# A change to a kernel

A Trainium2 kernel in raw Bass. Each change is traced through the code before it is run; then its result is given, and at the end why.

## The inputs

From the reference program:

~~~python
D_MODEL = 2048
BATCH = 1
SEQ = 256
DEPTH = 1
S5_WIDTH = D_MODEL // 2
S5_GROUP = 16
S5_GROUPS = S5_WIDTH // S5_GROUP
S5_STATE = 64
S5_DT_MIN = 0.001
S5_DT_MAX = 0.1
DN_HEADS = 8
DN_DK = 128
DN_DV = 128
DN_QK_WIDTH = DN_HEADS * DN_DK
DN_V_WIDTH = DN_HEADS * DN_DV
DN_CONV = 4
DN_CHUNK = 64
DN_DT_MIN = 0.001
DN_DT_MAX = 0.1
FFN_DIM = 5632
FFN_CONV = 3
NORM_EPS = 1e-6
OFF_U = S5_WIDTH
OFF_QKV = OFF_U + 2 * DN_QK_WIDTH + DN_V_WIDTH
OFF_Z = OFF_QKV + DN_V_WIDTH
OFF_BETA = OFF_Z + DN_HEADS
OFF_ALPHA = OFF_BETA + DN_HEADS
OFF_GS = OFF_ALPHA + D_MODEL
N_IN = OFF_GS + D_MODEL
SPLITS = [OFF_U, OFF_QKV, OFF_Z, OFF_BETA, OFF_ALPHA, OFF_GS]
GRID_W = 64
CTX_LEN = 256
D_MIX = D_MODEL
D_ATTN = D_MIX // 2
D_RWKV = D_MIX - D_ATTN
HEAD_DIM = 64
N_HEADS_A = D_ATTN // HEAD_DIM
N_KV_HEADS = 4
GQA_GROUP = N_HEADS_A // N_KV_HEADS
WINDOW = 128
BLOCK = 128
BAND = BLOCK + 2 * WINDOW
ROPE_BASE = 10000.0
RWKV_HEAD = 64
N_HEADS_R = D_RWKV // RWKV_HEAD
def setup_inputs(seed=0):
    out = dict(first_inputs(seed))
    for name, value in second_inputs(seed + 1).items():
        if name != "x":
            out[name + "_2"] = value
    return out
def setup_inputs(seed=0):
    import zlib
    import numpy as np
    out = dict(_drawn_inputs(seed))
    spreads = {}
    factors = {'mix_norm_w': 4.271,
     's5_log_dt': 38.352,
     's5_a_re': 64.0,
     's5_a_im': 38.128,
     's5_b_re': 52.584,
     's5_b_im': 54.912,
     's5_c_re': 53.32,
     's5_c_im': 53.736,
     'dn_norm_w': 8.0,
     'ffn_norm_w': 3.855,
     'final_norm_w': 2.742,
     'ada_b_2': 2.781,
     'norm1_g_2': 5.249,
     'norm2_g_2': 26.113,
     'attn_sink_2': 8.0,
     'w_up_2': 13.557,
     'k_k_2': 200.0,
     'k_a_2': 5.173,
     'lnx_g_2': 172.43,
     'lnx_b_2': 200.0,
     'w0_2': 3.664}
    for name, (base, spread) in spreads.items():
        noise = np.random.default_rng([zlib.crc32(name.encode()), seed]).standard_normal(out[name].shape)
        drawn = base * np.exp(spread * noise) if base else spread * noise
        out[name] = jnp.asarray(drawn.astype(out[name].dtype))
    for name, factor in factors.items():
        out[name] = (out[name] * factor).astype(out[name].dtype)
    return out
~~~

## The kernel

This version passes the check below. Parts that the changes do not touch are left out, as marked.

~~~python
import concourse.bass as bass
from concourse import mybir
from contextlib import ExitStack, contextmanager
import numpy as np
F32 = mybir.dt.float32
F32R = mybir.dt.float32r
U32 = mybir.dt.uint32
ALU = mybir.AluOpType
ACT = mybir.ActivationFunctionType
AX = mybir.AxisListType
ds = bass.ds
P = 128
# ... lines 13 to 28 left out
DECAY = float(np.float32(np.exp(-0.5)))
# ... lines 30 to 33 left out
    def did(self, name):
        assert self.names[self.k % len(self.names)] == name, (self.names[self.k % len(self.names)], name)
        self.k += 1
        return self.sem
    def at(self, i, name):
        return self.sem, i * len(self.names) + (self.names.index(name) + 1)
    def before(self, i, bodies=1):
# ... lines 41 to 55 left out
PARAMS = [("mix_norm", 16), ("ffn_norm", 16), ("final_norm", 16), ("a_re", 32), ("a_im", 32),
          ("log_dt", 32), ("s5_d", 8), ("conv", 96), ("dn_norm", 1), ("a_log", 1), ("dt_bias", 1),
          ("ffn_conv", 264), ("ada_b", 96), ("norm1", 16), ("norm2", 16), ("final2", 16),
          ("sink", 16), ("ts_prev", 28), ("ts_next", 28), ("w0", 16), ("a0", 16), ("k_k", 8),
# ... lines 60 to 65 left out
def program(nc, d):
    ctx = ExitStack()
    with ctx:
# ... lines 69 to 73 left out
        def steps(name, names):
            return Steps(sem(name), names.split())
# ... lines 76 to 166 left out
        na = steps("na", "sq0 sq1 sq2 sq3 sqrt")
        nv = steps("nv", "var rec h0 h1 h2 h")
        np_ = steps("np_", "sum")
        sa = steps("split_act", "hi0 hi1 hi2 hi3")
        sv = steps("split_dve", "lo0 lo1 lo2 lo3")
# ... lines 172 to 181 left out
        def split_hi(act, rnd, k, width=PW):
# ... lines 183 to 187 left out
            act.activation(w_hi[:, k % 4, 0:width], raw[:, k // 2, (k % 2) * PW:(k % 2) * PW + width],
                           ACT.Copy).then_inc(hi_ready, 1)
# ... lines 190 to 253 left out
        def split_act(act, m, out_hi, n, shift=None):
            for q in range(4):
                act.wait_ge(*nv.at(n, ("h0", "h1", "h2", "h")[q]))
                if shift is None:
                    act.activation(out_hi[:, 4 * q:4 * q + 4, :], hf[:, 4 * q:4 * q + 4, :], ACT.Copy)\
# ... lines 259 to 283 left out
        def b4(n):
            return quarters(pa[n])
        ada_landed = [sem(f"ada_landed{n}") for n in range(4)]
        ada_used, ada_copied, ada_cols, cv_in = sem("ada_used"), sem("ada_copied"), sem("ada_cols"), sem("cv_in")
        cva = steps("cva", "silu")
        q_names = " ".join
        s5_in, s5_ct_in, io_in, mask_in = sem("s5_in"), sem("s5_ct_in"), sem("io_in"), sem("mask_in")
        s5ca = steps("s5_coef_act", "dt mag sin half")
        s5cv = steps("s5_coef_dve", "p1 p2 done")
        s5v = steps("s5_v", q_names(
# ... lines 294 to 296 left out
        s5a = steps("s5_a", q_names(["u"] + [f"sp_{q} sn_{q} hs_{q} sq_{q} cos_{q}" for q in range(4)] + ["gelu"]))
        s5p = steps("s5_p", q_names([f"bu_{q}" if q == 0 else f"bu_{q} y_{q - 1}" for q in range(4)] + ["y_3"]))
        l2a = steps("l2_a", "sq sqrt")
        l2v = steps("l2_v", "eps rec mul")
        l2p = steps("l2_p", "sum")
        rwa = steps("rows_act", "beta exp ln ea egc kdec cols")
        rwv = steps("rows_dve", "neg g gc kdec")
        rwp = steps("rows_pe", "cols")
        dna = steps("dn_a", q_names(["k v q e1 bv"] + [f"vn{c}" for c in range(NCH)] + ["sq sqrt"]))
        dnv = steps("dn_v", q_names(
            ["sel df kb el qg kg kd em at aqm aq init"] + [f"ur{c} st{c}" for c in range(NCH)]
            + ["var rec o1 o2"]))
        dnp = steps("dn_p", q_names(
            ["gc eg be kt kk kq vt"] + [f"ks{c} vn{c} o{c} st{c}" for c in range(NCH)] + ["sum"]))
# ... lines 311 to 313 left out
        glu_v = steps("glu_v", "out")
        mrg_v, mrg_a, mrg_lo = steps("mrg_v", "sum"), sem("mrg_hi"), sem("mrg_lo")
# ... lines 316 to 360 left out
        def ada_act(act, block, m):
            act.wait_ge(ada_used, block * 4 + 4)
            act.wait_ge(ada_cols, block)
            act.activation(ada_row[0:2], po[m][0:2, :], ACT.Copy).then_inc(ada_copied, 1)
# ... lines 365 to 369 left out
        def s5_coef_act(act):
            act.activation(s_w[:, 0, :], pcol("log_dt", 0, 32), ACT.Exp).then_inc(s5ca.did("dt"), 1)
            act.wait_ge(*s5cv.at(0, "p1"))
            act.activation(s_w[:, 2, :], s_w[:, 1, :], ACT.Exp).then_inc(s5ca.did("mag"), 1)
            act.wait_ge(*s5cv.at(0, "p2"))
            act.activation(s_w[:, 6, :], s_w[:, 3, :], ACT.Sin).then_inc(s5ca.did("sin"), 1)
            act.activation(s_w[:, 7, :], s_w[:, 3, :], ACT.Sin, scale=0.5).then_inc(s5ca.did("half"), 1)
# ... lines 377 to 416 left out
        def s5_act(act):
            with act.Fori(0, 8) as i:
# ... lines 419 to 421 left out
                act.activation(s_u[:], u[:, ds(i, 1), :], ACT.Copy).then_inc(s5a.did("u"), 1)
                for q in range(4):
# ... lines 424 to 426 left out
                    act.activation(s_sin[:, b, 0, :], s_fr[:, b, :], ACT.Sin, scale=2 * PI_IN)\
                       .then_inc(s5a.did(f"sp_{q}"), 1)
                    act.activation(s_sin[:, b, 1, :], s_fr[:, b, :], ACT.Sin, scale=-2 * PI_IN)\
                       .then_inc(s5a.did(f"sn_{q}"), 1)
                    act.wait_ge(*(s5a.at(i, f"cos_{q - 1}") if q else s5a.before(i)))
                    act.activation(s_hs[:], s_fr[:, b, :], ACT.Sin, scale=PI_IN).then_inc(s5a.did(f"hs_{q}"), 1)
# ... lines 433 to 435 left out
                    act.activation(s_cos[:, b, :], s_hs[:], ACT.Copy, scale=-2.0, bias=1.0)\
# ... lines 437 to 542 left out
        def unit_dve(dve, n, base_t, scale):
            with dve.Fori(0, 4) as i:
                j = i + 4 * n
                dve.wait_ge(*l2p.at(j, "sum"))
                dve.tensor_scalar(d_rn[:], pa[0][:].rearrange("p (a t) -> p a t", a=2), EPS, scale,
# ... lines 548 to 554 left out
        def rows_act(act):
            act.activation(d_rows[H8, 2, :], graw[H8, 0, :], ACT.Sigmoid).then_inc(rwa.did("beta"), 1)
            act.wait_ge(*rwv.at(0, "neg"))
            act.activation(d_g[H8, 1, :], d_g[H8, 1, :], ACT.Exp).then_inc(rwa.did("exp"), 1)
            act.wait_ge(*rwa.at(0, "exp"))
            act.activation(d_g[H8, 1, :], d_g[H8, 1, :], ACT.Ln, bias=1.0).then_inc(rwa.did("ln"), 1)
            act.activation(d_el[H8, 0, 0:1], pcol("a_log")[H8], ACT.Exp).then_inc(rwa.did("ea"), 1)
            act.wait_ge(*rwv.at(0, "gc"))
            act.activation(d_rows[H8, 1, :], d_rows[H8, 0, :], ACT.Exp).then_inc(rwa.did("egc"), 1)
            act.wait_ge(*rwv.at(0, "kdec"))
            act.activation(d_g[H8, 0, :], d_g[H8, 0, :], ACT.Exp).then_inc(rwa.did("kdec"), 1)
            act.wait_ge(*rwp.at(0, "cols"))
            act.activation(d_cols[:], pa[0][:, 0:48].rearrange("p (a b c) -> p a b c", a=2, b=3), ACT.Copy)\
               .then_inc(rwa.did("cols"), 1)
        def rows_dve(dve, link):
            g0, g1 = d_g[H8, 0, :], d_g[H8, 1, :]
            link(dve.tensor_scalar(g0, graw[H8, 1, :], pcol("dt_bias")[H8], None, ALU.add))
            link(dve.tensor_scalar(g1, g0, -1.0, None, ALU.mult))
            dve.tensor_tensor(g1, g1, g0, ALU.min).then_inc(rwv.did("neg"), 1)
            dve.wait_ge(*rwa.at(0, "ea"))
            link(dve.scalar_tensor_tensor(g1, g0, 0.0, g1, ALU.max, ALU.add))
# ... lines 576 to 583 left out
            dve.tensor_tensor(g0.rearrange("p (c t) -> p c t", t=C), gcc[:, :, C - 1:C].broadcast_to([HEADS, NCH, C]),
# ... lines 585 to 649 left out
        def dn_act(act):
            with act.Fori(0, 4) as i:
                act.wait_ge(*dnv.before(i))
                settle(act)
                act.activation(d_k[:], qkv[:, ds(i * 2 + 8, 2), :], ACT.Copy).then_inc(dna.did("k"), 1)
                act.activation(d_v[:], qkv[:, ds(i * 2 + 16, 2), :], ACT.Copy).then_inc(dna.did("v"), 1)
                act.activation(d_q[:], qkv[:, ds(i * 2, 2), :], ACT.Copy).then_inc(dna.did("q"), 1)
                act.wait_ge(*dnv.at(i, "df"))
                act.activation(d_e1[:], d_e1[:], ACT.Exp).then_inc(dna.did("e1"), 1)
                act.wait_ge(*dnp.at(i, "vt"))
                settle(act)
                for a in range(2):
                    for t in range(2):
                        m = a * 2 + t
                        last = act.activation(d_bv[:, m, :], pa[3][:, m * P:m * P + P], ACT.Copy,
                                              scale=d_cols[:, t, 1, ds(i * 2 + a, 1)])
                last.then_inc(dna.did("bv"), 1)
                for c in range(NCH):
                    _, r = tok(c)
                    act.wait_ge(*dnp.at(i, f"vn{c}"))
                    act.activation(d_vn[r], pa[1][r, 0:2 * P].rearrange("p (a n) -> p a n", a=2), ACT.Copy)\
# ... lines 671 to 677 left out
        def dn_dve(dve):
            def b2(n):
                return pa[n][:].rearrange("p (a t) -> p a t", a=2)
            with dve.Fori(0, 4) as i:
# ... lines 682 to 700 left out
                dve.wait_ge(*dnp.at(i, "kt"))
# ... lines 702 to 711 left out
                dve.tensor_tensor(i_a[:], b4(0), i_a[:], ALU.mult).then_inc(dnv.did("at"), 1)
# ... lines 713 to 715 left out
                dve.tensor_tensor(d_at[:], b4(2), d_at[:], ALU.mult).then_inc(dnv.did("aq"), 1)
# ... lines 717 to 742 left out
        def dn_pe(pe):
# ... lines 744 to 748 left out
            with pe.Fori(0, 4) as i:
# ... lines 750 to 755 left out
                each(lambda a, t, m, s: pe.transpose(pa[3][:, m], d_k[:, a, s], ident[:]), "kt")
# ... lines 757 to 761 left out
                each(lambda a, t, m, s: pe.transpose(pa[3][:, m], d_v[:, a, s], ident[:]), "vt")
# ... lines 763 to 782 left out
                    for a in range(2):
                        o = slice(a * T + c * C, a * T + c * C + C)
                        pe.matmul(pa[2][:, o], d_s[:, a, :], d_qg[:, a, cols], start=True, stop=False)
                        mm = pe.matmul(pa[2][:, o], d_vn[r, a, :], d_at[r, 2 * a + t, r], start=False, stop=True)
                    mm.then_inc(dnp.did(f"o{c}"), 1)
                    for a in range(2):
                        mm = pe.matmul(pa[3][:, a * P:a * P + P], d_kd[r, 2 * a + t, :], d_vn[r, a, :], start=True, stop=True)
                    mm.then_inc(dnp.did(f"st{c}"), 1)
                    ada_chunk_dn(pe, i, c)
                pe.wait_ge(*dna.at(i, "sq"))
                pe.matmul(pa[0][:], ones[:], d_qg[:], start=True, stop=True).then_inc(dnp.did("sum"), 1)
                ada_columns(pe, i + ADA_DN)
        xc = sb("xc", [KD, T], A0 + 32)
        hc_hi = sb("hc_hi", [KD, T], A0, F32R)
        hc_lo = sb("hc_lo", [KD, T], A0 + 16, F32R)
        T2 = 2 * T
        zkv = sb("zkv", [16, T2], A0 + 32)
        zk, zv = zkv[:, 0:8, :], zkv[:, 8:16, :]
        zl = sb("zl", [2, T2], A0 + 64)
        kv = sb("kv", [4, T2], A0 + 68)
        zg = sb("zg", [2, T], A0 + 76)
        zr = sb("zr", [8, T], A0)
        q = sb("q", [8, T], A0 + 8)
        ts0 = sb("ts0", [28], A0 + 78)
        t_cos = sb("t_cos", [T], H0)
        t_sin = sb("t_sin", [T], H0 + 1)
        t_perm = sb("t_perm", [P], H0 + 2)
        t_rot = sb("t_rot", [T], H0 + 2.5)
        t_q = sb("t_q", [T], H0 + 3.5)
        t_s = sb("t_s", [4, T2], H0 + 4.5)
        t_v = sb("t_v", [4, T], H0 + 12.5)
        t_band = sb("t_band", [2, T2], H0 + 16.5)
        t_pt = sb("t_pt", [4, 4, P], H0 + 20.5)
        t_dg = sb("t_dg", [4, P], H0 + 28.5)
        t_st = sb("t_st", [4, 4], H0 + 30.5)
        def pair(name, shape, offset, size):
            return [sb(f"{name}{e}", shape, offset + e * size) for e in range(2)]
        k_s, k_a = pair("k_s", [T2], H0, 2), pair("k_a", [T2], H0 + 4, 2)
        k_kd = sb("k_kd", [T2], H0 + 8)
        k_cs = sb("k_cs", [T2], H0 + 10)
        k_gi = sb("k_gi", [T2], H0 + 12)
        k_gp = sb("k_gp", [T2], H0 + 14)
        j_a, j_t = pair("j_a", [4, P], H0, 2), pair("j_t", [4, P], H0 + 4, 2)
        j_tt, j_p = pair("j_tt", [4, P], H0 + 8, 2), pair("j_p", [4, P], H0 + 12, 2)
        k_kk = sb("k_kk", [T2], H0 + 16)
        k_vt = sb("k_vt", [4, P], H0 + 18)
        k_g, k_bh, k_kh = (pair(n, [T2], H0 + o, 2) for n, o in (("k_g", 20), ("k_bh", 24), ("k_kh", 28)))
        R2, R3, R4, RAW = A0 + 16, A0 + 68, A0 + 78.25, 32
        k_ah = pair("k_ah", [T2], R2, 2)
        k_rh = pair("k_rh", [T], R2 + 4, 1)
        k_nv = pair("k_nv", [2, P], R2 + 6, 1)
        k_ur, k_u, k_S, k_st = (pair(n, [P], R2 + o, 0.5)
                                for n, o in (("k_ur", 8), ("k_u", 9), ("k_S", 10), ("k_st", 11)))
        k_y = sb("k_y", [T], R2 + 12)
        k_x = sb("k_x", [T], R2 + 13)
        k_bo = sb("k_bo", [T], R2 + 14)
        k_ln = sb("k_ln", [T], R2 + 15)
        k_masks = sb("k_masks", [10, P], R3)
        k_bd = sb("k_bd", [P], R3 + 5)
        k_w = sb("k_w", [4, P], R3 + 5.5)
        k_rst = sb("k_rst", [T2], R4)
        k_nt = pair("k_nt", [4, P], R4 + 2.75, 2)
        k_nrm = sb("k_nrm", [T2], R4 + 6.75)
        k_bt, k_kt, k_ab, k_ak = (pair(n, [4, P], RAW + o, 2)
                                  for n, o in (("k_bt", 0), ("k_kt", 4), ("k_ab", 8), ("k_ak", 12)))
        o_hi = sb("o_hi", [KD, T], H0, F32R)
        o_lo = sb("o_lo", [KD, T], H0 + 16, F32R)
        def order(e):
            return range(NCH) if e == 0 else range(NCH - 1, -1, -1)
        xc_in = sem("xc_in")
        mix_set = sem("mix_set")
        att_in, rwk_in = sem("att_in"), sem("rwk_in")
        k_up_in, k_gate_in = sem("k_up_in"), sem("k_gate_in")
        rop = steps("rope_pe", "rot")
        rov = steps("rope_dve", "sin cos add")
        vtp, vta = sem("att_v_pe"), sem("att_v_act")
        ata = steps("att_act", "q p0 p1 p2 p3 e t0 t1 t2 t3 o")
        atv = steps("att_dve", "s0 s1 s2 s3 m0 m1 m2 m3 c n d den r g0 g1 g2 g3")
        atp = steps("att_pe", "s0 s1 s2 s3 t0 t1 t2 t3 o")
        low_a = sem("low_act")
# ... lines 863 to 870 stand in the diff
                    + " ".join(f"cs{e} sm{e} t{e} kd{e} b0{e} b1{e} kh{e} ah{e} bo{e}" for e in range(2))
                    + " bo2 kq sq "
                    + " ".join((" ".join(f"im{e}{x} nt{e}{x}" + (f" ab{e}{x} ak{e}{x}" if x == "l" else "")
                                         for e in range(2))) + (" init eps " if x == "c" else " ")
                               + turns_of(x, [["ur{e}{x}{c}"], ["sa{e}{x}{c}", "sb{e}{x}{c}"]], "part{s}" if x == "c" else "")
                               + (" kk rh0 rh1" if x == "c" else "") for x in "cl")
                    + " y1 yc eps2 rec2 n1 n2 bv add out")
        rkp = steps("rk_p", "s0 a0 s1 a1 vt bt0 kt0 bt1 kt1 "
                    + " ".join(f"head0{x} head1{x} "
                               + " ".join(f"im{e}{x} nt{e}{x}" + (f" ab{e}{x} ak{e}{x}" if x == "l" else "")
                                          for e in range(2)) + f" nv0{x} nv1{x} " + ("sum " if x == "c" else "")
                               + turns_of(x, [["ks{e}{x}{c}"], ["u{e}{x}{c}"],
                                              (["y{e}{x}{c}"] if x == "l" else []) + ["st{e}{x}{c}"]])
                               for x in "cl")
                    + " mean gate bonus var")
        k0a, k0v, k0p = steps("k0_act", "sqrt"), steps("k0_dve", "kq sq eps rec kk"), steps("k0_pe", "sum")
        bank = (pa, po)
        jinv = [(sem(f"jinv_pe{e}"), sem(f"jinv_dve{e}"), (j_a[e][:], j_t[e][:], j_tt[e][:], j_p[e][:]), bank[e],
                 "tt" if e == 0 else "t") for e in range(2)]
        def mix_scales(dve, link, row, scale, g):
            link(dve.scalar_tensor_tensor(nscale[:, row, :], scale, 1.0, pcol(g, 0, KD), ALU.add, ALU.mult))
        def project2(pe):
            def piece(rnd, k, o, half, wide, turn):
                tiles = [(s, half * 8 + s) for s in range(8)]
                if not wide:
                    return products(pe, rnd, k, tiles, o % 4, h_hi, h_lo, half == 0, half == 1, turn)
                if turn is not None:
                    pe.wait_ge(free[o % 4], turn)
                pe.wait_ge(lo_ready, rnd * 8 + k + 1)
                for n, (s, t) in enumerate(tiles):
                    hi, lo = (w[:, k % 4, s * P:s * P + P] for w in (w_hi, w_lo))
                    for w, ctx_in, lat_in, last in ((lo, hc_hi, h_hi, False), (hi, hc_lo, h_lo, False),
                                                    (hi, hc_hi, h_hi, True)):
                        first = half == 0 and n == 0 and w is lo
                        end = half == 1 and n == 7 and last
                        pe.matmul(po[o % 4][:, 0:T], w, ctx_in[:, t, :], start=first, stop=False,
                                  skip_group_check=True)
                        mm = pe.matmul(po[o % 4][:, T:T2], w, lat_in[:, t, :], start=False, stop=end,
                                       skip_group_check=True)
                return mm
            def part(rounds, r_off, wide):
                with pe.Fori(0, rounds) as i:
                    for k in range(8):
                        turn = i + (TURN0["w_in2"] + r_off) if k % 2 == 0 else None
                        piece(i + (ROUND0["w_in2"] + r_off), k, k // 2, k % 2, wide(k // 2), turn).then_inc(used, 1)
            part(5, 0, lambda o: True)
            part(1, 5, lambda o: o < 2)
            part(4, 6, lambda o: False)
        def shifted(dve, out, src, n, wide, at, inc):
            if wide:
                out, src = (v.rearrange("p (s t) -> p s t", s=2) for v in (out, src))
                a, b = (slice(None), slice(1, T)), (slice(None), slice(0, T - 1))
            else:
                a, b = (slice(1, T),), (slice(0, T - 1),)
            P0 = (slice(None),)
            dve.tensor_scalar(out, src, ts0[:, n], None, ALU.mult).then_inc(shift_sum, 1)
            dve.wait_ge(shift_sum, at + 1)
            dve.scalar_tensor_tensor(out[P0 + a], src[P0 + b], par[:, ds_of(COL["ts_prev"], n)], out[P0 + a],
                                     ALU.mult, ALU.add).then_inc(shift_sum, 1)
            dve.wait_ge(shift_sum, at + 2)
            dve.scalar_tensor_tensor(out[P0 + b], src[P0 + a], par[:, ds_of(COL["ts_next"], n)], out[P0 + b],
                                     ALU.mult, ALU.add).then_inc(inc, 1)
        shift_sum = sem("shift_sum")
        def ds_of(col, n):
            return ds(n.start + col, 1) if not isinstance(n, slice) else slice(col + n.start, col + n.start + 1)
        def rope_pe(pe, n0, tile, count):
            for j in range(count):
                pe.wait_ge(*rov.before(n0 + j))
                pe.matmul(pa[0][:, 0:T], t_perm[:], tile(j), start=True, stop=True).then_inc(rop.did("rot"), 1)
        def rope_dve(dve, n0, tile, count):
            for j in range(count):
                n = n0 + j
                dve.wait_ge(*rop.at(n, "rot"))
                dve.tensor_tensor(t_rot[:], pa[0][:, 0:T], t_sin[:], ALU.mult).then_inc(rov.did("sin"), 1)
                dve.tensor_tensor(tile(j), tile(j), t_cos[:], ALU.mult).then_inc(rov.did("cos"), 1)
                dve.wait_ge(*rov.at(n, "cos"))
                dve.tensor_tensor(tile(j), tile(j), t_rot[:], ALU.add).then_inc(rov.did("add"), 1)
                dve.wait_ge(*rov.at(n, "add"))
        def att_v_pe(pe):
            for j in range(2):
# ... lines 951 to 955 left out
        def att_v_act(act):
            for j in range(2):
                act.wait_ge(vtp, j + 1)
                act.activation(t_v[:, :, j * P:j * P + P], pa[1][:].rearrange("p (n c) -> p n c", n=4), ACT.Copy)\
# ... lines 960 to 984 left out
        def att_act(act, g):
            with act.Fori(0, 4) as i:
# ... lines 987 to 989 left out
                act.activation(t_q[:], q[:, ds(b, 1), :], ACT.Copy).then_inc(ata.did("q"), 1)
                act.wait_ge(*atv.at(b, "n"))
                for n in range(4):
                    act.activation(t_s[:, n, :], t_s[:, n, :], ACT.Exp, bias=t_st[:, 1, n:n + 1], scale=0.125,
                                   accum_out=t_st[:, 2, n:n + 1]).then_inc(ata.did(f"p{n}"), 1)
                act.wait_ge(*atv.at(b, "d"))
                act.activation(t_st[:, 3, :], t_st[:, 3, :], ACT.Exp).then_inc(ata.did("e"), 1)
                for n in range(4):
                    act.wait_ge(*atp.at(b, f"t{n}"))
                    act.activation(t_pt[:, n], quarters(po[n]), ACT.Copy).then_inc(ata.did(f"t{n}"), 1)
                act.wait_ge(*atp.at(b, "o"))
                settle(act)
                act.activation(q[:, ds(b, 1), :], po[0][:, 0:T], ACT.Copy).then_inc(ata.did("o"), 1)
# ... lines 1003 to 1027 left out
        def ffn_up_act(act, phase, f, round_act):
            def body(i, rnd, k):
# ... lines 1030 to 1037 left out
                if k % 4 == 3:
                    act.wait_ge(ff_prod, j + (KF * f + 1))
                    settle(act)
                    act.activation(f_hi[:, ds(j, 1), :], conv_v[:], ACT.Copy).then_inc(ff_hi, 1)
            round_act(act, phase, 22, body)
        def ffn_up_dve(dve, phase, f, round_dve, conv):
            def body(i, rnd, k):
                o, j = k // 2, i * 2 + k // 4
                w = lambda n: par[:, ds(i * 4 + (COL["ffn_conv"] + 88 * n + o), 1)]
                at = i * 8 + (CONV0 + 2 * o)
                if k % 4 == 1 and f == 0:
                    dve.wait_ge(used, rnd * 8 + k + 1)
                    conv(dve, conv_a[:], o, w, 3, at).then_inc(free[o], 1)
                if k % 4 == 3:
                    dve.wait_ge(used, rnd * 8 + k + 1)
                    if f == 0:
                        conv(dve, conv_v[:], o, w, 3, at).then_inc(free[o], 1)
                        dve.wait_ge(*freed(phase, i, 4, o))
                        dve.wait_ge(ff_silu, j + 1)
                        dve.tensor_tensor(conv_v[:], conv_v[:], conv_a[:], ALU.mult).then_inc(ff_prod, 1)
                        dve.wait_ge(ff_prod, j + 1)
                    else:
                        dve.wait_ge(*freed(phase, i, 4, o - 1))
                        dve.tensor_tensor(conv_v[:], po[o][:, 0:T], conv_a[:], ALU.mult).then_inc(free[o], 1)
                        dve.wait_ge(*freed(phase, i, 4, o))
                        dve.sem_inc(ff_prod, 1)
                    dve.wait_ge(ff_hi, j + (KF * f + 1))
                    dve.tensor_tensor(f_lo[:, ds(j, 1), :], conv_v[:], f_hi[:, ds(j, 1), :].bitcast(F32),
                                      ALU.subtract).then_inc(ff_lo, 1)
            round_dve(dve, phase, 22, body)
        def ffn_down_act(act, phase, final=False):
            def body(i, final):
                for q in range(24):
                    if not final or q + LOOK < 24:
                        split_hi(act, i * 3 + (ROUND0[phase] + q // 8), q % 8 + LOOK, down_width(q + LOOK))
            with act.Fori(0, 3 if final else 4) as i:
                body(i, False)
            if final:
                body(3, True)
        def ffn_down_dve(dve, phase, f, final=False):
            def body(i, final):
                for q in range(24):
                    rnd = i * 3 + (ROUND0[phase] + q // 8)
                    if q % 6 == 5:
                        o = q // 6
                        xt = x[:, ds(i * 4 + o, 1), :]
                        dve.wait_ge(used, rnd * 8 + q % 8 + 1)
                        if f:
                            dve.scalar_tensor_tensor(xt, po[o][:, 0:T], mod[:, ds(i * 4 + (80 + o), 1)], xt,
                                                     ALU.mult, ALU.add).then_inc(free[o], 1)
                        else:
                            dve.tensor_tensor(xt, po[o][:, 0:T], xt, ALU.add).then_inc(free[o], 1)
                    if not final or q + LOOK < 24:
                        split_lo(dve, rnd, q % 8 + LOOK, down_width(q + LOOK))
            with dve.Fori(0, 3 if final else 4) as i:
                body(i, False)
            if final:
                body(3, True)
        def half(a):
            return slice(64 * a, 64 * a + 64)
        def off(x):
            return 0 if x == "c" else T
        def rk_pool(pool):
            def load(j, n, landed):
                pool.dma_start(k_w[:, n:n + 2], d["rk_w"][ds(j, 1), :, n:n + 2, :].rearrange("a p n c -> p (a n) c"))\
                    .then_inc(landed, 16)
            load(0, 0, k_up_in)
            load(0, 2, k_gate_in)
            with pool.Fori(1, 8) as j:
                pool.wait_ge(*rkp.at(j - 1, "a1"))
                settle(pool)
                load(j, 0, k_up_in)
                pool.wait_ge(*rkp.before(j))
                settle(pool)
                load(j, 2, k_gate_in)
        def rk_act(act):
            with act.Fori(0, 8) as j:
                def then(ins, name):
                    ins.then_inc(rka.did(name), 1)
                    act.wait_ge(*rka.at(j, name))
                for e in range(2):
                    act.wait_ge(*rkp.at(j, f"s{e}"))
                    settle(act)
                    then(act.activation(k_s[e][:], bank[e][0][:], ACT.Sigmoid, bias=par[:, ds(j + (COL["w0"] + 8 * e), 1)]),
                         f"s{e}")
                    act.wait_ge(*rkp.at(j, f"a{e}"))
# ... lines 1124 to 1136 stand in the diff
                    then(act.activation(k_kt[e][:], quarters(bank[e][3]), ACT.Copy), f"kt{e}")
                for x in "cl":
                    for e in range(2):
                        act.wait_ge(*rkp.at(j, f"nv{e}{x}"))
                        act.activation(k_nv[e][:], bank[e][1][:, 0:T].rearrange("p (n c) -> p n c", n=2), ACT.Copy)\
                           .then_inc(rka.did(f"nv{e}{x}"), 1)
                    if x == "c":
                        act.wait_ge(*rkv.at(j, "eps"))
                        act.activation(k_nrm[:], k_nrm[:], ACT.Sqrt).then_inc(rka.did("sqrt"), 1)
                    for s in range(NCH):
                        for e in range(2):
                            c = order(e)[s]
                            r = half(c % 2)
                            act.wait_ge(*rkp.at(j, f"u{e}{x}{c}"))
                            act.activation(k_u[e][r], bank[e][1][r, 0:P], ACT.Copy).then_inc(rka.did(f"u{e}{x}{c}"), 1)
                act.wait_ge(*rkp.at(j, f"y0l{NCH - 1}"))
                then(act.activation(k_y[:], pa[2][:, 0:T], ACT.Copy), "y0")
                act.wait_ge(*rkv.at(j, "yc"))
                then(act.activation(k_ln[:], k_y[:], ACT.Square), "sq2")
                act.wait_ge(*rkv.at(j, "eps2"))
                then(act.activation(k_ln[:], k_ln[:], ACT.Sqrt), "sqrt2")
        def first_keys_dve(dve):
            dve.tensor_scalar(k_kk[:], zk[:, 0, :], pcol("k_k"), None, ALU.mult).then_inc(k0v.did("kq"), 1)
            dve.wait_ge(*k0v.at(0, "kq"))
            dve.tensor_tensor(k_nrm[:], k_kk[:], k_kk[:], ALU.mult).then_inc(k0v.did("sq"), 1)
            dve.wait_ge(*k0p.at(0, "sum"))
            dve.tensor_scalar(k_nrm[:], pa[2][:], 1e-12, None, ALU.max).then_inc(k0v.did("eps"), 1)
            dve.wait_ge(*k0a.at(0, "sqrt"))
            dve.reciprocal(k_nrm[:], k_nrm[:]).then_inc(k0v.did("rec"), 1)
            dve.wait_ge(*k0v.at(0, "rec"))
            dve.tensor_tensor(k_kk[:], k_kk[:], k_nrm[:], ALU.mult).then_inc(k0v.did("kk"), 1)
            dve.wait_ge(*k0v.at(0, "kk"))
        def rk_dve(dve):
            with dve.Fori(0, 8) as j:
                def then(ins, name):
                    ins.then_inc(rkv.did(name), 1)
                    dve.wait_ge(*rkv.at(j, name))
                def signal(ins, name):
                    ins.then_inc(rkv.did(name), 1)
                def scale(name, e=0):
                    return par[:, ds(j + (COL[name] + 8 * e), 1)]
                def tile(v, lat=False):
                    w = v[:, ds(j, 1), T:T2] if lat else v[:, ds(j, 1), :]
                    return w.rearrange("p a t -> p (a t)")
                dve.wait_ge(*rkp.before(j))
                signal(dve.tensor_copy(k_bh[1][:], tile(zv)), "vs")
# ... lines 1183 to 1189 stand in the diff
                    dve.wait_ge(*rka.at(j, f"a{e}"))
# ... lines 1191 to 1199 stand in the diff
                then(dve.tensor_tensor(k_bo[:], k_bo[:], k_x[:], ALU.add), "bo2")
                then(dve.tensor_scalar(k_kk[:], zkv[:, ds(j + 1, 1), :].rearrange("p a t -> p (a t)"),
                                       par[:, ds(j + (COL["k_k"] + 1), 1)], None, ALU.mult), "kq")
                signal(dve.tensor_tensor(k_nrm[:], k_kk[:], k_kk[:], ALU.mult), "sq")
                for x in "cl":
                    for e in range(2):
                        m = 6 + 2 * e
                        dve.wait_ge(*rkp.at(j, f"im{e}{x}"))
                        signal(dve.tensor_tensor(j_a[e][:], quarters(bank[e][0]), bc4(k_masks[:, 6:7, :]), ALU.mult),
                               f"im{e}{x}")
                        dve.wait_ge(*rkp.at(j, f"nt{e}{x}"))
                        signal(dve.tensor_tensor(k_nt[e][:], quarters(bank[e][1]), bc4(k_masks[:, m:m + 1, :]), ALU.mult),
                               f"nt{e}{x}")
                        if x == "l":
                            m = bc4(k_masks[:, m + 1:m + 2, :])
                            dve.wait_ge(*rkp.at(j, f"ab{e}{x}"))
                            signal(dve.tensor_tensor(k_ab[e][:], quarters(bank[e][2]), m, ALU.mult), f"ab{e}{x}")
                            dve.wait_ge(*rkp.at(j, f"ak{e}{x}"))
                            signal(dve.tensor_tensor(k_ak[e][:], quarters(bank[e][3]), m, ALU.mult), f"ak{e}{x}")
                    if x == "c":
                        dve.memset(k_S[0][:], 0.0)
                        dve.memset(k_S[1][:], 0.0).then_inc(rkv.did("init"), 1)
                        dve.wait_ge(*rkp.at(j, "sum"))
                        dve.tensor_scalar(k_nrm[:], pa[2][:], 1e-12, None, ALU.max).then_inc(rkv.did("eps"), 1)
                        dve.wait_ge(*rkv.at(j, "eps"))
                        settle(dve)
                    invert_dve(dve, j * 2 + (x == "l"), jinv, k_masks)
                    for s in range(NCH):
                        for e in range(2):
                            c = order(e)[s]
                            r, n = half(c % 2), c // 2
                            dve.wait_ge(*rkp.at(j, f"ks{e}{x}{c}"))
                            dve.wait_ge(*rka.at(j, f"nv{e}{x}"))
                            signal(dve.tensor_tensor(k_ur[e][r], k_nv[e][r, n, :], bank[e][0][r, 0:P], ALU.subtract),
                                   f"ur{e}{x}{c}")
                        for e in range(2):
                            c = order(e)[s]
                            end = off(x) + c * C + (C - 1 if e == 0 else 0)
                            g = k_g[e][:, end:end + 1]
                            dve.wait_ge(*rkp.at(j, f"st{e}{x}{c}"))
                            then(dve.scalar_tensor_tensor(k_st[e][:], bank[e][3][:, 0:P], g, k_bd[:], ALU.mult, ALU.mult),
                                 f"sa{e}{x}{c}")
                            signal(dve.scalar_tensor_tensor(k_S[e][:], k_S[e][:], g, k_st[e][:], ALU.mult, ALU.add),
                                   f"sb{e}{x}{c}")
                        if x == "c":
                            part = k_nrm[:, s * P:s * P + P]
                            dve.wait_ge(*rka.at(j, "sqrt"))
                            signal(dve.reciprocal(part, part), f"part{s}")
                    if x == "c":
                        dve.wait_ge(*rkv.at(j, f"part{NCH - 1}"))
                        signal(dve.tensor_tensor(k_kk[:], k_kk[:], k_nrm[:], ALU.mult), "kk")
                        for e in range(2):
                            signal(dve.tensor_tensor(k_rh[e][:], tile(zr), k_g[e][:, T:T2], ALU.mult), f"rh{e}")
                dve.wait_ge(*rka.at(j, "y0"))
                then(dve.tensor_tensor(k_y[:], po[2][:, 0:T], k_y[:], ALU.add), "y1")
                dve.wait_ge(*rkp.at(j, "mean"))
                then(dve.scalar_tensor_tensor(k_y[:], pa[0][:, 0:T], -1.0 / 64, k_y[:], ALU.mult, ALU.add), "yc")
                dve.wait_ge(*rkp.at(j, "var"))
                then(dve.tensor_scalar(k_ln[:], pa[0][:, 0:T], 1.0 / 64, 64e-5, ALU.mult, ALU.add), "eps2")
                dve.wait_ge(*rka.at(j, "sqrt2"))
                then(dve.reciprocal(k_ln[:], k_ln[:]), "rec2")
                then(dve.tensor_tensor(k_y[:], k_y[:], k_ln[:], ALU.mult), "n1")
                then(dve.tensor_scalar(k_y[:], k_y[:], scale("lnx_g"), scale("lnx_b"), ALU.mult, ALU.add), "n2")
                dve.wait_ge(*rkp.at(j, "bonus"))
                then(dve.tensor_tensor(k_x[:], pa[2][:, 0:T], tile(zv, True), ALU.mult), "bv")
                then(dve.tensor_tensor(k_y[:], k_y[:], k_x[:], ALU.add), "add")
                then(dve.tensor_tensor(tile(zr), pa[1][:, 0:T], k_y[:], ALU.mult), "out")
        def rk_pe(pe):
            with pe.Fori(0, 8) as j:
                pe.wait_ge(k_up_in, j * 16 + 16)
                pe.wait_ge(*rkv.before(j))
                settle(pe)
                for e in range(2):
                    for n in range(2):
                        pe.matmul(bank[e][n][:], k_w[half(e), n, :], zl[half(e), n, :], start=True, stop=True)\
                          .then_inc(rkp.did("sa"[n] + str(e)), 1)
                pe.wait_ge(*rkv.at(j, "vs"))
                for n in range(4):
                    mm = pe.transpose(pa[3][:, n * P:n * P + P], k_bh[1][:, n * P:n * P + P], ident[:])
                mm.then_inc(rkp.did("vt"), 1)
                for e in range(2):
# ... lines 1281 to 1283 left out
                    mm.then_inc(rkp.did(f"bt{e}"), 1)
                    pe.wait_ge(*rkv.at(j, f"kh{e}"))
                    if e == 0:
                        pe.wait_ge(*rka.at(j, "vt"))
                    for n in range(4):
                        mm = pe.transpose(bank[e][3][:, n * P:n * P + P], k_kh[e][:, n * P:n * P + P], ident[:])
                    mm.then_inc(rkp.did(f"kt{e}"), 1)
                pe.wait_ge(*rkv.at(j, "bo1"))
                pe.wait_ge(*rka.at(j, "kt1"))
                for x in "cl":
                    if x == "l":
                        pe.wait_ge(*rkv.at(j, "rh1"))
                    for a in range(2):
                        for e in range(2):
# ... lines 1298 to 1301 left out
                            if a:
                                pe.wait_ge(*rkp.at(j, f"head{e}{x}"))
                            for out, (name, w, m) in zip(bank[e], products_of):
# ... lines 1305 to 1310 left out
                                if a:
                                    mm.then_inc(rkp.did(f"{name}{e}{x}"), 1)
                            if a == 0:
                                mm.then_inc(rkp.did(f"head{e}{x}"), 1)
                    for e in range(2):
                        pe.wait_ge(*rkv.at(j, f"nt{e}{x}"))
                        for a in range(2):
                            for n in range(2):
                                o = n * P + 64 * a
                                mm = pe.matmul(bank[e][1][:, o:o + 64], k_nt[e][:, 2 * a + n, :],
                                               k_vt[:, n + (2 if x == "l" else 0), half(a)], start=True, stop=True)
                        mm.then_inc(rkp.did(f"nv{e}{x}"), 1)
                    if x == "c":
                        pe.wait_ge(*rkv.at(j, "sq"))
                        pe.matmul(pa[2][:], k_bd[:], k_nrm[:], start=True, stop=True).then_inc(rkp.did("sum"), 1)
# ... lines 1326 to 1329 left out
                    pe.wait_ge(*rka.at(j, f"nv1{x}"))
# ... lines 1331 to 1333 left out
                    for s in range(NCH):
                        for e in range(2):
# ... lines 1336 to 1341 left out
                            pe.matmul(bank[e][0][r, 0:P], k_ah[e][:, off(x) + c * C:off(x) + c * C + C], k_S[e][:],
                                      start=True, stop=True).then_inc(rkp.did(f"ks{e}{x}{c}"), 1)
                        for e in range(2):
# ... lines 1345 to 1352 left out
                            mm.then_inc(rkp.did(f"u{e}{x}{c}"), 1)
                        for e in range(2):
# ... lines 1355 to 1357 left out
                            pe.wait_ge(*rka.at(j, f"u{e}{x}{c}"))
                            if x == "l":
# ... lines 1360 to 1362 left out
                                for a in range(2):
                                    pe.matmul(y[half(a), o], k_u[e][r, half(a)], k_ab[e][r, 2 * a + n, r],
                                              start=False, stop=False)
                                    mm = pe.matmul(y[half(a), o], k_vt[r, blk, half(a)], k_ak[e][r, 2 * a + n, r],
                                                   start=False, stop=True)
                                mm.then_inc(rkp.did(f"y{e}{x}{c}"), 1)
                            pe.matmul(bank[e][3][:, 0:P], k_bt[e][r, blk, :], k_u[e][r], start=True, stop=False)
                            pe.matmul(bank[e][3][:, 0:P], k_kt[e][r, blk, :], k_vt[r, blk, :], start=False, stop=True)\
                              .then_inc(rkp.did(f"st{e}{x}{c}"), 1)
                pe.wait_ge(*rkv.at(j, "y1"))
                pe.matmul(pa[0][:, 0:T], k_bd[:], k_y[:], start=True, stop=True).then_inc(rkp.did("mean"), 1)
                pe.wait_ge(k_gate_in, j * 16 + 16)
                pe.matmul(pa[1][:, 0:T], k_w[:, 2, :], zg[:, 0, :], start=True, stop=False)
                pe.matmul(pa[1][:, 0:T], k_w[0:32, 3, :], zg[0:32, 1, :], start=False, stop=True)\
                  .then_inc(rkp.did("gate"), 1)
                pe.matmul(pa[2][:, 0:T], k_bd[:], k_bo[:], start=True, stop=True).then_inc(rkp.did("bonus"), 1)
                pe.wait_ge(*rka.at(j, "sq2"))
                pe.matmul(pa[0][:, 0:T], k_bd[:], k_ln[:], start=True, stop=True).then_inc(rkp.did("var"), 1)
        def after_rwkv(sp):
            sp.wait_ge(*rkp.before(8))
            sp.wait_ge(*rka.before(8))
# ... lines 1384 to 1403 left out
        def block2_act(act, round_act):
# ... lines 1405 to 1411 left out
            def on_kv(i, rnd, k):
                if k % 2:
                    act.wait_ge(used, rnd * 8 + k + 1)
                    settle(act)
                    act.activation(kv[:, ds(k // 2, 1), :], po[k // 2][:], ACT.Copy).then_inc(free[k // 2], 1)
            def on_q(i, rnd, k):
                if k % 2:
                    act.wait_ge(used, rnd * 8 + k + 1)
                    settle(act)
                    act.activation(q[:, ds(i * 4 + k // 2, 1), :], po[k // 2][:, 0:T], ACT.Copy)\
# ... lines 1422 to 1438 left out
            for n, src in enumerate((q, zr)):
                for m in range(2):
                    s = slice(8 * n + 4 * m, 8 * n + 4 * m + 4)
                    act.activation(o_hi[:, s, :], src[:, 4 * m:4 * m + 4, :], ACT.Copy).then_inc(sa.did(f"hi{2 * n + m}"), 1)
# ... lines 1443 to 1592 left out
        def _(act):
# ... lines 1594 to 1603 left out
            for k in range(LOOK):
                act.wait_ge(landed[k // 2], 16)
                act.activation(w_hi[:, k, :], raw[:, k // 2, (k % 2) * PW:(k % 2) * PW + PW], ACT.Copy)\
# ... lines 1607 to 1611 left out
            act.activation(graw[0:HEADS], pa[1][0:HEADS, :].rearrange("p (a t) -> p a t", a=2), ACT.Copy)\
               .then_inc(ab_read, 1)
            def on_u(i, rnd, k):
                if k % 2:
                    act.wait_ge(used, rnd * 8 + k + 1)
                    settle(act)
                    act.activation(u[:, ds(i * 4 + k // 2, 1), :], evacuate(k // 2), ACT.Copy)\
# ... lines 1619 to 1655 left out
            act.activation(ys_hi[:], u[:], ACT.Copy).then_inc(branch_done, 1)
            act.activation(yd_hi[:], z[:], ACT.Copy).then_inc(branch_done, 1)
# ... lines 1658 to 1663 left out
            def on_merge(i, rnd, k):
# ... lines 1665 to 1667 left out
                act.activation(m_hi[:, o, :], gates[:, o, :], ACT.Copy).then_inc(mrg_a, 1)
# ... lines 1669 to 1679 left out
        def _(dve):
# ... lines 1681 to 1698 left out
            def conv(dve, out, bank, w, taps, at):
                src = po[bank]
                ins = dve.tensor_scalar(out, src[:, 0:T], w(taps - 1), None, ALU.mult)
                for n, j in enumerate(range(taps - 2, -1, -1)):
# ... lines 1703 to 1705 left out
                    ins = dve.scalar_tensor_tensor(out[:, s:T], src[:, 0:T - s], w(j), out[:, s:T],
# ... lines 1707 to 1821 left out
    before = same & (t[:, None] < t[None, :])
# ... lines 1823 to 1827 left out
def layout(i):
# ... lines 1829 to 1847 left out
    bt = np.zeros((8, P, 2, P), f32)
    ct = np.zeros((8, P, 4, 2, 32), f32)
    for g in range(64):
        j, e = g // 2, g % 2
        t, q = j // 4, j % 4
        for r in range(2):
            bt[t, 32 * q + 16 * e:32 * q + 16 * e + 16, r, 64 * e:64 * e + 64] = b[r, g].T
            ct[t, 64 * e:64 * e + 64, q, r, 16 * e:16 * e + 16] = c[r, g].T
    out["s5_b"], out["s5_c"] = bt, ct
# ... lines 1857 to 1886 left out
def block2_layout(a, out, parts):
# ... lines 1888 to 1915 left out
    parts.update({
# ... lines 1917 to 1920 left out
        "a0": np.concatenate([cols(g["a0"][0, e]) for e in range(2)], 1),
# ... lines 1922 to 1950 left out
~~~

## The check

Each version is built for the chip and then run in the instruction-level simulator with its race detector on. The run must end, and the outputs must be finite and agree with the reference within bounds. A version can fail by a data race, a semaphore race, a deadlock, NaN or inf, wrong values, a read of memory that it has not written, or a refusal by the build. The simulator fills memory that was never written with NaN and refuses most reads of bytes that still belong to an earlier tile.

## Change 1, to the kernel above

~~~diff
--- before.py
+++ after.py
@@ -863,8 +863,8 @@
         def turns_of(x, names, after=""):
             return " ".join(" ".join(n.format(e=e, x=x, c=order(e)[s]) for group in names for e in range(2) for n in group)
                             + " " + after.format(s=s) for s in range(NCH))
-        rka = steps("rk_a", "s0 a0 s1 a1 vt "
-                    + " ".join(f"g{e} gi{e} gp{e} bt{e} kt{e}" for e in range(2)) + " "
+        rka = steps("rk_a", "s0 a0 s1 a1 "
+                    + " ".join(f"gi{e} gp{e} g{e} " + ("vt " if e == 0 else "") + f"bt{e} kt{e}" for e in range(2)) + " "
                     + " ".join(f"nv0{x} nv1{x} " + ("sqrt " if x == "c" else "") + turns_of(x, [["u{e}{x}{c}"]]) for x in "cl")
                     + " y0 sq2 sqrt2")
         rkv = steps("rk_v", "vs "
@@ -1124,13 +1124,14 @@
                     settle(act)
                     then(act.activation(k_a[e][:], bank[e][1][:], ACT.Sigmoid, bias=par[:, ds(j + (COL["a0"] + 8 * e), 1)]),
                          f"a{e}")
-                act.wait_ge(*rkp.at(j, "vt"))
-                then(act.activation(k_vt[:], b4(3), ACT.Copy), "vt")
                 for e in range(2):
                     act.wait_ge(*rkv.at(j, f"sm{e}"))
-                    then(act.activation(k_g[e][:], k_cs[:], ACT.Exp, scale=-DECAY), f"g{e}")
-                    then(act.activation(k_gi[:], k_cs[:], ACT.Exp, scale=DECAY), f"gi{e}")
-                    then(act.activation(k_gp[:], k_gp[:], ACT.Exp, scale=-DECAY), f"gp{e}")
+                    act.activation(k_gi[:], k_cs[:], ACT.Exp, scale=DECAY).then_inc(rka.did(f"gi{e}"), 1)
+                    act.activation(k_gp[:], k_gp[:], ACT.Exp, scale=-DECAY).then_inc(rka.did(f"gp{e}"), 1)
+                    act.activation(k_g[e][:], k_cs[:], ACT.Exp, scale=-DECAY).then_inc(rka.did(f"g{e}"), 1)
+                    if e == 0:
+                        act.wait_ge(*rkp.at(j, "vt"))
+                        act.activation(k_vt[:], b4(3), ACT.Copy).then_inc(rka.did("vt"), 1)
                     act.wait_ge(*rkp.at(j, f"bt{e}"))
                     then(act.activation(k_bt[e][:], quarters(bank[e][2]), ACT.Copy), f"bt{e}")
                     act.wait_ge(*rkp.at(j, f"kt{e}"))
@@ -1183,7 +1184,7 @@
                 for e in range(2):
                     dve.wait_ge(*rka.at(j, f"s{e}"))
                     if e:
-                        dve.wait_ge(*rka.at(j, "gi0"))
+                        dve.wait_ge(*rka.at(j, "g0"))
                     s, b = (k_s[e][:], k_cs[:]) if e == 0 else (k_s[e][:, ::-1], k_cs[:, ::-1])
                     then(dve.tensor_tensor_scan(b, k_rst[:], s, 0.0, ALU.mult, ALU.add), f"cs{e}")
                     signal(dve.tensor_tensor(k_gp[:], k_cs[:], k_s[e][:], ALU.subtract), f"sm{e}")
@@ -1191,9 +1192,10 @@
                     then(dve.tensor_scalar(k_kd[:], k_a[e][:], 1.0, scale("k_a"), ALU.subtract, ALU.mult), f"t{e}")
                     then(dve.scalar_tensor_tensor(k_kd[:], k_kd[:], 1.0, tile(zk), ALU.add, ALU.mult), f"kd{e}")
                     then(dve.tensor_tensor(k_bh[e][:], k_kk[:], k_a[e][:], ALU.mult), f"b0{e}")
-                    dve.wait_ge(*rka.at(j, f"gp{e}"))
+                    dve.wait_ge(*rka.at(j, f"gi{e}"))
                     signal(dve.tensor_tensor(k_bh[e][:], k_bh[e][:], k_gi[:], ALU.mult), f"b1{e}")
                     signal(dve.tensor_tensor(k_kh[e][:], k_kd[:], k_gi[:], ALU.mult), f"kh{e}")
+                    dve.wait_ge(*rka.at(j, f"gp{e}"))
                     signal(dve.tensor_tensor(k_ah[e][:], k_kk[:], k_gp[:], ALU.mult), f"ah{e}")
                     bo = k_bo if e == 0 else k_x
                     then(dve.scalar_tensor_tensor(bo[:], k_kd[:, T:T2], scale("r_k"), tile(zr), ALU.mult, ALU.mult), f"bo{e}")
~~~

### Trace

1. Hunks in order.
   - Hunk 1 reorders the `rka` names. `vt` moves from before `g0` to after `g0`, and each direction's order becomes `gi gp g`.
   - Hunk 2 reorders the ACT stream in the same way. It drops the self-waits of `then` on g/gi/gp, and it moves the `k_vt` copy out of `pa[3]` to after `g0`.
   - Hunk 3, DVE: the e=1 wait before rewriting `k_cs` becomes `g0` instead of `gi0`.
   - Hunk 4, DVE: before `b1{e}` the wait becomes `gi{e}` instead of `gp{e}`, and a wait on `gp{e}` is added before `ah{e}`.
   - No shape, address or bank changes.

2. Do names and increments agree? The new list begins s0=1, a0=2, s1=3, a1=4, gi0=5, gp0=6, g0=7, vt=8, bt0=9, kt0=10, gi1=11, gp1=12, g1=13, bt1=14, kt1=15. The old list was s0 to a1, vt=5, g0=6, gi0=7, gp0=8, bt0=9, kt0=10, g1=11, gi1=12, gp1=13, and then the same. Both have 15 names before `nv0c`, so `rka.before(8)` is unchanged. The `did` calls run s0 a0 s1 a1, then gi0 gp0 g0 vt bt0 kt0, then gi1 gp1 g1 bt1 kt1, so the assertion in `did` holds. Closed.

3. Are the three unwaited activations on ACT independent? gi reads `k_cs` and writes `k_gi`. gp reads and writes `k_gp` element by element. g reads `k_cs` and writes `k_g[e]`. None reads another's output, and vt reads `pa[3]` and writes `k_vt`. The Trainium skill's PSUM page gives ScalarE a strict FIFO queue, and `rka` has only ACT's increments, so count 5 is gi0's, 6 is gp0's and 7 is g0's. No other increment can meet those waits. Closed.

4. DVE reads for e=0. `b10` and `kh0` read `k_gi` after a wait for `gi0` (5). `ah0` reads `k_gp` after a wait for `gp0` (6). The `k_gp` input of gp0 comes from `sm0`, for which ACT waits. All are ordered.

5. Reuse of the single buffers for e=1. `cs1` overwrites `k_cs`, which gi0 and g0 read; the wait `g0` (7) covers both, and that is why hunk 3 moved it from `gi0`. `sm1` overwrites `k_gp`, which `ah0` read on DVE; `then(... "bo0")` waits for a count above `ah0`'s. ACT's gi1 overwrites `k_gi`, which `b10` and `kh0` read; ACT waits for `sm1`, whose count lies above both. Closed.

6. Does anything read `k_g[e]` early, now that g comes after gp? Its printed readers are `sa`, `sb` and `rh`, all in the turns loop or after it. Before them DVE waits for `rka` `nv{e}{x}`, above 15 and so above `g1` (13). Closed.

7. `pa[3]` and `k_vt`. PE writes `pa[3]` with the vt transposes. ACT waits for `rkp` `vt` and copies. PE waits for `rka` `vt` (now 8) before the kt0 transposes rewrite `pa[3]`. PE's nv matmuls read `k_vt` after its wait for `kt1` (15). Can this cycle? ACT reaches vt after `sm0`, which needs only `s0`; PE's vt needs `vs` and the earlier matmuls. PE's kt0 needs `kh0`, which needs `gi0`. No cycle appears in the printed lines.

8. The moved `vt` was also a link in DVE's ordering. Which other memory does PE's vt step touch? The transposes read `k_bh[1]`:
   `pe.transpose(pa[3][:, n * P:n * P + P], k_bh[1][:, n * P:n * P + P], ident[:])`.
   DVE fills it at the top with `signal(dve.tensor_copy(k_bh[1][:], tile(zv)), "vs")`, and DVE later overwrites it at e=1:
   `then(dve.tensor_tensor(k_bh[e][:], k_kk[:], k_a[e][:], ALU.mult), f"b0{e}")`.
   `k_bh` is a pair at H0+24 with size 2, so `k_bh[1]` is the one buffer at H0+26 in all three accesses. The question is what makes the `b01` write follow the vt transposes.

9. In the old order, DVE's wait `gp0` was 8 and `gi0` was 7, both above vt=5. ACT had waited for `rkp` `vt` before raising 5, so DVE's e=0 wait and its e=1 wait each carried the fact that the transposes had completed.

10. In the new order, DVE's `rka` waits up to `b01` are, in turn: s0 (1), a0 (2), gi0 (5), gp0 (6), s1 (3), g0 (7), a1 (4). The highest is 7, and vt is 8. What does ACT wait for before raising 7? `rkp` s0, a0, s1, a1, which are PE counts 1 to 4, and `rkv` `sm0`. PE's vt is count 5 and comes after a1 on PE. So 7 on `rka` proves only that the four projection matmuls are done.

11. Could another wait close it? DVE's only direct `rkp` wait in this stretch is `rkp.before(j)` at the top of the trip, which covers the previous trip. The self-waits `cs`, `t`, `kd`, `b0` and `bo` are on `rkv`, raised by DVE alone. The `wait_ge` on `a{e}` is the one line between hunks 3 and 4 and is printed. PE's bt0 and kt0 follow vt, but DVE waits for neither ACT's `bt0` (9) nor `kt0` (10) before `b01`. The left-out lines 1281 to 1283 are on PE after vt, and a wait on PE there cannot hold DVE back before `b01`.

12. Trip j=0: `vs` is signalled, PE may stand at its four vt transposes, and DVE can run e=0 and e=1 with `rka` at 7 and write `k_bh[1]` at `b01`. Trip 4 has the same relative counts plus a fixed offset, and trip 7 the same. In practice PE's vt starts early, so the values probably come out right. The reads by PE and the write by DVE nevertheless have no semaphore path between them, and the Trainium skill's overview page says engines synchronize only through semaphores.

13. Remaining places. `b01` is the first write into `k_bh[1]` after `vs`; `b11` follows it. `k_bh[0]` has no vt reader. `k_kh`, `k_ah`, `k_kd` and `k_bo` keep their order. The dropped ACT self-waits matter to no printed reader.

14. Forecast: one fault, present in every trip. DVE's `b01` overwrites `k_bh[1]` while PE's vt transposes may still read it, because the wait `g0` now lies below `vt` in the `rka` count. No deadlock or build refusal comes before it. The race detector should report this write-after-read as a data race, even though the likely timing leaves the numbers right.

Verdict before the run: it fails with a data race (chance of passing: 7 in 100).

### Result

The version failed with a data race.

~~~text
RaceCondition: Single-core race (core 0)
WRITE(k_bh1_170) without proper synchronization with prior op READ(k_bh1_170) which is PE instruction #16242, but this WRITE is only synchronized with PE instructions through #16241.
Prior Instruction I-11395 :  PE Matmult wait:S[rk_v]>=R[PE_tmp_11392] out=[dt.float32@pa3_set:[[512, 128], [1, 128]]] in=[dt.float32@ident_54_set:[[128, 128], [1, 128]], dt.float32@k_bh1_170_set:[[512, 128], [1, 128]]] start_tensor_calc=True stop_tensor_calc=True is_transpose=True tile_size=(128, 128) tile_position=(0, 0) 
Current Instruction I-6679 : DVE TensorTensor wait:S[rk_v]>=R[DVE_tmp_6676] out=[dt.float32@k_bh1_170_set:[[512, 128], [1, 512]]] in=[dt.float32@k_kk_165_set:[[512, 128], [1, 512]], dt.float32@k_a1_152_set:[[512, 128], [1, 512]]] op=AluOpType.mult  update:S[rk_v]++1
~~~

## Trying a fix

Steps 8 to 12 found this fault. READ(k_bh1_170), PE #16242, is a `vt` transpose; the WRITE is DVE's `b01`, synchronized with PE only through #16241. While `b01` overwrites the buffer that the `vt` transposes read, a repair must put `vt` completion before `b01`. Waiting there on `rkp` leaves the shorter `g0` wait intact.

~~~diff
--- before.py
+++ after.py
@@ -1192,4 +1192,6 @@
                     then(dve.tensor_scalar(k_kd[:], k_a[e][:], 1.0, scale("k_a"), ALU.subtract, ALU.mult), f"t{e}")
                     then(dve.scalar_tensor_tensor(k_kd[:], k_kd[:], 1.0, tile(zk), ALU.add, ALU.mult), f"kd{e}")
+                    if e:
+                        dve.wait_ge(*rkp.at(j, "vt"))
                     then(dve.tensor_tensor(k_bh[e][:], k_kk[:], k_a[e][:], ALU.mult), f"b0{e}")
                     dve.wait_ge(*rka.at(j, f"gi{e}"))
~~~

The last transpose raises `rkp` `vt`, so the new wait places all four reads before `b01`. PE needs only `vs` and its earlier projection matmuls to get there, so no cycle forms. No name or increment is added, and every count stays. The remaining risk is another order that the moved `vt` used to carry in left-out lines; the printed buffers show none, which makes a pass likely. Chance of passing: 91 in 100.

The patched version passed the check.

The pass confirms that the wait on `rkp` `vt` closes the race and that no cycle or second fault shows in the simulator; the patched version was not run on a chip. The patch cures the fault and keeps the whole change. DVE gives up only running `b01` ahead of the transposes. Waiting for `rka` `vt` at the same place would also serve, but would hold DVE for ACT's copy too.

## Why change 1 failed

The rule: the overwrite of a buffer must be ordered, directly or through other waits, after every earlier read of it by another engine. In the first kernel DVE's `gp0` and `gi0` waits lay above `vt` in `rka` and carried PE's completion to DVE.

The Trainium skill's TensorE page says matmuls complete in program order, so the increment on the last transpose covers all four. With no order between the two engines, a chip could transpose overwritten data.

The trace in hindsight. The forecast before the run was right. Step 10 decided it, and step 9 names the lost protection correctly. Recounted, the 15 names per trip before `nv0c`, PE's `vt` as 5 and the buffer at H0+26 all hold. Step 12's "the values probably come out right" and step 14's "likely timing leaves the numbers right" are guesses that no run tested. Step 11 met the left-out PE lines and rightly set them aside, since DVE waits before `b01` for nothing that PE signals after them. The failing run settles that no build refusal or deadlock came first. The trace named no second fault, and the pass of the patched version supports the closures of steps 3 to 7 in the simulator.

To carry over. When a step is moved later in an engine's semaphore order, list every wait by another engine that used to lie above it and now lies below it, and see what completion it carried by transitivity, including reads of buffers that the edit never names.
